# A change to a kernel

A Trainium2 kernel in raw Bass. Each change is traced through the code before it is run; then its result is given, and at the end why.

## The inputs

From the reference program:

~~~python
D_MODEL = 1024
BATCH = 1
SEQ = 1024
DEPTH = 2
N_MIXERS = 2
RMS_EPS = 1e-6
SB_HEADS = 8
SB_HEAD_DIM = D_MODEL // SB_HEADS
SB_WIDTH = SB_HEADS * SB_HEAD_DIM
Q_BLOCK = 128
HG_HEAD_K = 128
HG_HEADS = D_MODEL // HG_HEAD_K
HG_HEAD_V = D_MODEL // HG_HEADS
HG_KEY_WIDTH = HG_HEADS * HG_HEAD_K
HG_VALUE_WIDTH = HG_HEADS * HG_HEAD_V
CHUNK = 64
kernel_name = "hybrid_stickbreaking_hgrn2_trunk"
_drawn_inputs = setup_inputs
def setup_inputs(seed: int = 0) -> dict:
    key = jax.random.key(seed)
    ks = jax.random.split(key, 12)
    n_a = (DEPTH + 1) // 2
    n_b = DEPTH // 2
    def normal(k, shape, scale):
        return jax.random.normal(k, shape, jnp.float32) * scale
    return {
        "x": normal(ks[0], (BATCH, SEQ, D_MODEL), 1.0),
        "sb_norm": 1.0 + normal(ks[1], (n_a, D_MODEL), 0.02),
        "sb_w_in": normal(ks[2], (n_a, D_MODEL, 4 * SB_WIDTH), D_MODEL ** -0.5),
        "sb_q_gain": 1.0 + normal(ks[3], (n_a, SB_HEAD_DIM), 0.02),
        "sb_k_gain": 1.0 + normal(ks[4], (n_a, SB_HEAD_DIM), 0.02),
        "sb_w_out": normal(ks[5], (n_a, SB_WIDTH, D_MODEL), SB_WIDTH ** -0.5),
        "hg_norm": 1.0 + normal(ks[6], (n_b, D_MODEL), 0.02),
        "hg_w_in": normal(ks[7], (n_b, D_MODEL, 2 * HG_KEY_WIDTH + 2 * HG_VALUE_WIDTH), D_MODEL ** -0.5),
        "hg_o_gain": 1.0 + normal(ks[8], (n_b, HG_HEAD_V), 0.02),
        "hg_w_out": normal(ks[9], (n_b, HG_VALUE_WIDTH, D_MODEL), HG_VALUE_WIDTH ** -0.5),
        "hg_lb_logits": normal(ks[10], (DEPTH, HG_KEY_WIDTH), 0.1),
    }
def setup_inputs(seed=0):
    import zlib
    import numpy as np
    out = dict(_drawn_inputs(seed))
    spreads = {}
    factors = {'sb_norm': 4.118,
     'sb_q_gain': 8.0,
     'sb_k_gain': 8.0,
     'hg_norm': 3.879,
     'hg_o_gain': 5.51,
     'hg_lb_logits': 8.0}
    for name, (base, spread) in spreads.items():
        noise = np.random.default_rng([zlib.crc32(name.encode()), seed]).standard_normal(out[name].shape)
        drawn = base * np.exp(spread * noise) if base else spread * noise
        out[name] = __import__('jax').numpy.asarray(drawn.astype(out[name].dtype))
    for name, factor in factors.items():
        out[name] = (out[name] * factor).astype(out[name].dtype)
    return out
~~~

## The kernel

This version passes the check below. Parts that the changes do not touch are left out, as marked.

~~~python
from contextlib import ExitStack
import concourse.bass as bass
from concourse import mybir
ALU = mybir.AluOpType
ACT = mybir.ActivationFunctionType
AX = mybir.AxisListType
F32 = mybir.dt.float32
F32R = mybir.dt.float32r
I32 = mybir.dt.int32
P = 128
D_MODEL = 1024
SEQ = 1024
KT = D_MODEL // P
TILES = SEQ // P
HEADS = D_MODEL // P
# ... lines 16 to 23 left out
def build_trunk(nc, x, sb_norm, sb_w_in, sb_q_gain, sb_k_gain, sb_w_out,
# ... lines 25 to 32 left out
    with ExitStack() as ctx:
        def sb(name, shape, dt=F32, into=ctx):
            return into.enter_context(nc.sbuf_tensor(name, shape, dt))
        consts = {
            "ident": sb("ident", [P, P]),
# ... lines 38 to 51 left out
        m_in = [sb(f"m_in{i}", [P, HEADS, P]) for i in range(2)]
        row_loaded = [ctx.enter_context(nc.semaphore(f"row_loaded{r}")) for r in range(HEADS)]
        def link(tag, layer):
            def sem(name):
                return ctx.enter_context(nc.semaphore(f"{tag}_{name}"))
# ... lines 57 to 59 left out
                    "w_parts_stored": [sem(f"w_parts_stored{i}") for i in range(2)],
# ... lines 61 to 72 left out
        p_proj = [ctx.enter_context(nc.psum_tensor(f"p_proj{i}", [P, 4, P], F32)) for i in range(2)]
# ... lines 74 to 77 left out
        with ExitStack() as first_layer:
# ... lines 79 to 92 left out
            w_qf_hi = ctx.enter_context(nc.sbuf_tensor("w_qf_hi", [P, KT, 2, P], F32R, side="right"))
# ... lines 94 to 123 left out
        last = act.activation(hi, source, ACT.Copy)
# ... lines 125 to 128 left out
        last = dve.tensor_tensor(lo, source, hi.bitcast(F32), ALU.subtract)
# ... lines 130 to 149 left out
        cols = slice(half * HALF, (half + 1) * HALF)
# ... lines 151 to 186 left out
def load_raw_half(sp, m_in, w_out, link, group, j):
    i, cols = split_rows(j)
    if j >= 2:
        sp.wait_ge(link["w_parts_stored"][i], group * 64 + 32)
    rows = w_out[0][bass.ds((group * 2 + j // 2) * P, P), cols]
    sp.dma_start(flat(m_in[0])[:, cols], rows).then_inc(link["w_raw_loaded"][i], 16)
def split_half_hi(act, m_in, link, group, j):
    i, cols = split_rows(j)
    act.wait_ge(link["w_raw_loaded"][i], (group * 2 + j // 2) * 16 + 16)
    act.activation(flat(m_in[1])[:, cols].bitcast(F32R), flat(m_in[0])[:, cols],
                   ACT.Copy).then_inc(link["w_hi_made"], 1)
def split_half_lo(dve, m_in, link, group, j):
    _, cols = split_rows(j)
    dve.wait_ge(link["w_hi_made"], group * 4 + j + 1)
    dve.tensor_tensor(flat(m_in[0])[:, cols].bitcast(F32R), flat(m_in[0])[:, cols], flat(m_in[1])[:, cols],
                      ALU.subtract).then_inc(link["w_lo_made"], 1)
def store_half(sp, m_in, w_out, link, group, j):
    i, cols = split_rows(j)
    sp.wait_ge(link["w_lo_made"], group * 4 + j + 1)
    for part in range(2):
        sp.dma_start(w_out[1 + part][bass.ds((group * 2 + j // 2) * P, P), cols],
                     flat(m_in[1 - part])[:, cols]).then_inc(link["w_parts_stored"][i], 16)
def split_and_store(sp, m_in, w_out, link, group):
# ... lines 210 to 217 left out
    for i in range(2):
        sp.wait_ge(link["w_parts_stored"][i], group * 64 + 64)
def load_w_out(sp, w_hi, w_lo, w_out, link, r):
    for part, dst in ((1, w_hi), (2, w_lo)):
        sp.dma_start(dst[:, r, :].bitcast(F32), w_out[part][r * P:(r + 1) * P, :]).then_inc(link["row_loaded"][r], 16)
# ... lines 223 to 225 left out
def build_attention(nc, c, small_inputs, x, gain, stage, m_in, link, w_in, w_out, ut_hi, ut_lo,
                    w_qkv_hi, w_qkv_lo, w_gate_hi, w_gate_lo, parts, p_proj, p_pair, mixed, flips):
    Z_UNITS = [1, 1, 1, 1, 2, 2, 2, 2]
    ENDS = [sum(Z_UNITS[:i + 1]) for i in range(TILES)]
    UNITS = ENDS[-1]
    NAT, GATE = TILES, 2
    def unit_blocks(i, u):
        if i == 4:
            return (slice(0, 3), slice(3, 5))[u]
# ... lines 235 to 244 stand in the diff
                           3: [("scores", 0, 5)],
                           4: [("scores", 0, 6)],
                           5: [("scores", 0, 7)],
                           6: [("scores", 1, 0)],
# ... lines 249 to 254 stand in the diff
                          4: [("turn", 0, 5)],
                          5: [("outputs", 0, 2), ("turn", 0, 6)],
                          6: [("turn", 0, 7), ("scores", 1, 1)],
                          7: [("outputs", 1, 0)],
                          8: [("outputs", 1, 1)],
                          9: [("turn", 1, 4), ("scores", 1, 6), ("turn", 1, 5)]}}
    LAST = {"before": {0: [("scores", 0, 7), ("row", 0, 0), ("row", 0, 1), ("outputs", 0, 2), ("mixed", 0, 2),
                           ("turn", 0, 6), ("row", 0, 2), ("head7", 0, 0), ("row", 0, 3), ("row", 0, 4), ("turn", 0, 7),
# ... lines 263 to 272 stand in the diff
        def sb(name, shape, dt=F32):
            return ctx.enter_context(nc.sbuf_tensor("a_" + name, shape, dt))
        def psum(name, shape):
            return ctx.enter_context(nc.psum_tensor("a_" + name, shape, F32))
# ... lines 277 to 287 stand in the diff
        kt_lo = [sb(f"kt_lo{b}", [P, SEQ], F32R) for b in range(2)]
# ... lines 289 to 300 stand in the diff
        x_sum_sq = [sb(f"x_sum_sq{i}", [P, 1]) for i in range(2)]
        x_mean_sq = [sb(f"x_mean_sq{i}", [P, 1]) for i in range(2)]
        x_inv_rms = [sb(f"x_inv_rms{i}", [P, 1]) for i in range(2)]
# ... lines 304 to 310 stand in the diff
        second_loaded = sem("second_loaded")
        first_hi_ready = sem("first_hi_ready")
        first_ready = sem("first_ready")
# ... lines 314 to 317 left out
        sums_ready = sem("sums_ready")
# ... lines 319 to 326 left out
        z_done = sem("z_done")
        sigmoids_ready = sem("sigmoids_ready")
        scan_done = sem("scan_done")
# ... lines 330 to 336 stand in the diff
        o_done = sem("o_done")
        o_gated = sem("o_gated")
        o_stored = link["stored"]
# ... lines 340 to 348 left out
        normed_ready = sem("normed_ready")
        x_turned = sem("x_turned")
        ut_hi_ready = sem("ut_hi_ready")
# ... lines 352 to 361 stand in the diff
                        if what == "turn":
                            for u in range(Z_UNITS[tile]):
                                events.append(("w", first_head + d, ENDS[tile] - Z_UNITS[tile] + u))
            return events
        turn_alone = {event: at for at, event in enumerate(turn_events(FIRST, True, 0))}
        turn_of = {event: at for at, event in enumerate(turn_events(PLAIN, True, 0))}
# ... lines 368 to 377 left out
        def heads(eng, step):
# ... lines 379 to 383 left out
            step(HEADS - 3, 1, PLAIN, True)
            step(HEADS - 2, 0, SQUEEZED, True)
            step(HEADS - 1, 1, LAST, False)
        def known_first(h):
            return isinstance(h, int) and h <= 0
        def splits_rows(h):
# ... lines 390 to 395 stand in the diff
            return bank[:, 0:blocks, :].rearrange("p s (g i) -> p g s i", i=QUARTER)
        block = ctx.enter_context(nc.Block())
        @block.sync
        def _(sp):
            def load_out(r):
                if r < KT - 1:
                    sp.wait_ge(link["rows_free"], r + 1)
                else:
                    sp.wait_ge(proj_done, USES * HEADS)
                load_w_out(sp, ut_hi, ut_lo, w_out, link, r)
            def load(h, p):
                if not known_first(h):
                    sp.wait_ge(w_ready[p], h)
                load_columns(sp, stage, w_in, h, p).then_inc(w_loaded[p], 16)
            def carry(h, j):
                sp.wait_ge(flipped, TILES * h + j + 1)
# ... lines 412 to 441 stand in the diff
                             gated[b][:, :]).then_inc(o_stored, 16)
            def load_x(i):
                if i >= 2:
                    sp.wait_ge(normed_ready, 2 * (i - 1))
                sp.dma_start(x_tile[i % 2][:, :], x[i * P:(i + 1) * P, :]).then_inc(x_loaded[i % 2], 16)
            load_x(0)
            sp.dma_start(gain_rows, gain[0:1, :].to_broadcast([P, D_MODEL])).then_inc(gain_loaded, 16)
# ... lines 449 to 463 left out
            load(1, 3)
            sp.dma_start(c["o_gain"][:, :], small_inputs["o_gain"].rearrange("a d -> d a"),
                         allow_slow_non_contiguous=True).then_inc(small_loaded, 16)
            for layer in range(2):
# ... lines 468 to 482 stand in the diff
            store(HEADS - 2, 0)
            for p in (2, 3):
                sp.wait_ge(w_ready[p], HEADS)
# ... lines 486 to 492 left out
        def _(act):
            def split_hi(h, p):
                if not known_first(h):
                    act.wait_ge(proj_done, USES * (h - 1) + (NAT if p < 3 else USES))
                act.wait_ge(w_loaded[p], 16 * h + 16)
                dst = w_qkv_hi[:, :, p, :] if p < 3 else w_gate_hi[:, :, :]
                act.activation(dst, stage[p][:, :, :], ACT.Copy).then_inc(w_hi_ready[p], 1)
            def load(h, p):
                act.wait_ge(w_ready[p], h)
                load_columns(act, stage, w_in, h, p).then_inc(w_loaded[p], 16)
            def split_hi_half(p, u):
# ... lines 504 to 507 left out
                act.activation(w_qkv_hi[:, 4 * u:4 * u + 4, p, :], stage[p][:, 4 * u:4 * u + 4, :],
                               ACT.Copy).then_inc((first_hi_ready, w_hi_ready[p])[u], 1)
# ... lines 510 to 517 left out
            def stream_hi(i, halves=range(2)):
                for half in halves:
                    use = 2 * i + half
                    act.wait_ge(x_turned, use + 1)
                    act.activation(ut_hi[:, 4 * half:4 * half + 4, i * P:(i + 1) * P],
                                   p_z[use % 3][:, :].rearrange("p (a b) -> p a b", a=4),
                                   ACT.Copy).then_inc(ut_hi_ready, 1)
            def sigmoids(h, b, i):
                for u in range(Z_UNITS[i]):
                    blocks = unit_blocks(i, u)
                    width = (blocks.stop - blocks.start) * P
                    unit = ENDS[i] - Z_UNITS[i] + u
                    act.wait_ge(z_done, UNITS * h + unit + 1)
                    if u == 0:
                        act.wait_ge(rms_ready, TILES * h + i + 1)
# ... lines 533 to 538 stand in the diff
                            act.wait_ge(weights_turned, turned_units(h - 1, ENDS[i + 6]))
# ... lines 540 to 549 stand in the diff
                    elif what == "turn":
                        for u in range(Z_UNITS[tile]):
# ... lines 552 to 568 stand in the diff
                act.activation(parts["last_hi"][:, 4 * part:4 * part + 4, :],
                               gated[b][:, part * HALF:(part + 1) * HALF].rearrange("p (a b) -> p a b", b=P),
                               ACT.Copy).then_inc(link["last_hi_ready"], 1)
            def copy_weights(h, j, u, bank):
                unit = ENDS[j] - Z_UNITS[j] + u
                act.wait_ge(weights_turned, turned_units(h, unit + 1))
                act.wait_ge(o_done, PAIRS * h + j // 2)
                blocks = unit_blocks(j, u)
                act.activation(wt_hi[:, j % 2, :, blocks, :],
                               by_quarter(bank, blocks.stop - blocks.start), ACT.Copy).then_inc(wt_hi_ready, 1)
            def gate_sigmoids(n, nb, i, t):
                act.wait_ge(proj_done, USES * n + i + 1)
                if not (isinstance(n, int) and n < 2):
                    act.wait_ge(o_stored, 16 * (n - 1))
                act.activation(gated[nb][:, t * HALF:(t + 1) * HALF], p_wide[i % 2],
                               ACT.Sigmoid).then_inc(gate_sigmoid, 1)
            def step(h, b, plan, projects):
                n, nb = h + 1, 1 - b
                for i in range(USES):
# ... lines 588 to 595 left out
                    if projects and i >= 3 and i % 2 == 1:
                        m = (i - 3) // 2
                        act.wait_ge(qk_turned, PAIRS * n + m + 1)
                        if known_first(n) and m == 0:
                            act.wait_ge(dve_made, 1)
                        if not (isinstance(n, int) and n < 2):
                            act.wait_ge(z_done, UNITS * (n - 1))
                        bank = turn_bank(plan, ("qk", m))
                        cols = slice(2 * m * P, (2 * m + 2) * P)
                        act.activation(qt_hi[nb][:, cols], bank[:, 0:2, :].rearrange("p a b -> p (a b)"),
# ... lines 606 to 611 stand in the diff
                        if t >= 4 or not known_first(n):
                            act.wait_ge(qk_turned, PAIRS * n + (t - 4) // 2 + 1)
                            act.wait_ge(v_ready, NAT * n + t - 3)
                        act.activation(raw[t % 4][:, :, :],
                                       p_proj[i % 2][:, 0:3, :],
                                       ACT.Copy).then_inc(raw_ready, 1)
# ... lines 618 to 653 left out
        def _(dve):
            def split_lo(h, p):
                if not known_first(h):
                    dve.wait_ge(proj_done, USES * (h - 1) + (NAT if p < 3 else USES))
# ... lines 658 to 660 left out
                dve.tensor_tensor(lo, stage[p][:, :, :], hi.bitcast(F32), ALU.subtract).then_inc(w_ready[p], 1)
            def split_lo_half(p, u):
# ... lines 663 to 666 left out
                dve.tensor_tensor(w_qkv_lo[:, 4 * u:4 * u + 4, p, :], stage[p][:, 4 * u:4 * u + 4, :],
                                  w_qkv_hi[:, 4 * u:4 * u + 4, p, :].bitcast(F32),
                                  ALU.subtract).then_inc((first_ready, w_ready[p])[u], 1)
# ... lines 670 to 681 left out
            def stream_lo(i, halves=range(2)):
                for half in halves:
                    use = 2 * i + half
                    dve.wait_ge(ut_hi_ready, use + 1)
                    part = (slice(None), slice(4 * half, 4 * half + 4), slice(i * P, (i + 1) * P))
                    dve.tensor_tensor(ut_lo[part], p_z[use % 3][:, :].rearrange("p (a b) -> p a b", a=4),
                                      ut_hi[part].bitcast(F32), ALU.subtract).then_inc(ut_ready, 1)
            def weigh(h, i):
                width = (i + 1) * P
                if known_first(h) and i == 0:
                    dve.wait_ge(pool_made, 8)
                dve.wait_ge(sigmoids_ready, UNITS * h + ENDS[i])
                chain = skip[i % 2][:, 0:width + 1][:, ::-1]
# ... lines 695 to 710 stand in the diff
                    head, half = of_head(h, b, d)
                    if what == "scores":
                        weigh(head, tile)
# ... lines 714 to 721 stand in the diff
                        split_mixed_lo(dve, m_in, parts, link, tile)
                    elif what == "head7":
                        last_head_lo(half, tile)
                    elif what == "turn":
                        for u in range(Z_UNITS[tile]):
                            event = w_event(plan, d, ENDS[tile] - Z_UNITS[tile] + u)
                            split_weights(head, tile, u, turn_bank(plan, event))
            def last_head_lo(b, part):
                dve.wait_ge(link["last_hi_ready"], part + 1)
                dve.tensor_tensor(parts["last_lo"][:, 4 * part:4 * part + 4, :],
# ... lines 732 to 742 stand in the diff
                blocks = unit_blocks(j, u)
                dve.tensor_tensor(wt_lo[:, j % 2, :, blocks, :], by_quarter(bank, blocks.stop - blocks.start),
                                  wt_hi[:, j % 2, :, blocks, :].bitcast(F32),
                                  ALU.subtract).then_inc(wt_ready, 1)
            def gate_outputs(h, b, g):
                dve.wait_ge(o_done, PAIRS * h + g + 1)
# ... lines 749 to 758 left out
            def step(h, b, plan, projects):
                n, nb = h + 1, 1 - b
                for i in range(USES):
# ... lines 762 to 770 left out
                    if known_first(n) and i == NAT:
# ... lines 772 to 774 left out
                        dve.tensor_tensor(c["logit_gap"][:, :], c["logits"][:, 1, :], c["logits"][:, 0, :],
                                          ALU.subtract).then_inc(dve_made, 1)
                    attend(h, b, plan, "before", i)
                    if projects and i >= 3 and i % 2 == 1:
                        m = (i - 3) // 2
                        dve.wait_ge(qk_hi_ready, PAIRS * n + m + 1)
                        if not (isinstance(n, int) and n < 2):
                            dve.wait_ge(z_done, UNITS * (n - 1))
                        bank = turn_bank(plan, ("qk", m))
                        cols = slice(2 * m * P, (2 * m + 2) * P)
                        dve.tensor_tensor(qt_lo[nb][:, cols], bank[:, 0:2, :].rearrange("p a b -> p (a b)"),
                                          qt_hi[nb][:, cols].bitcast(F32), ALU.subtract)
                        dve.scalar_tensor_tensor(out=kt_lo[nb][:, cols],
# ... lines 788 to 806 stand in the diff
                                          ALU.subtract).then_inc(v_ready, 1)
                    if projects and i == 3:
                        split_lo(n, 3)
                    if projects and i == 8 and not (isinstance(n, int) and n == HEADS - 1):
# ... lines 811 to 830 left out
        def _(pool):
# ... lines 832 to 841 left out
            pool.memset(c["ident"][:, :], 0.0).then_inc(pool_made, 1)
# ... lines 843 to 848 left out
            for i in range(2):
                pool.memset(skip[i][:, SEQ:SEQ + 1], 1.0).then_inc(pool_made, 1)
            pool.memset(diagonal[:, :], 0.0).then_inc(pool_made, 1)
            rms_of_x(1)
            def step(h, b, plan, projects):
# ... lines 854 to 856 left out
                for i in range(NAT):
                    if known_first(n) and i + 2 < TILES:
                        rms_of_x(i + 2)
                    if known_first(n) and i == NAT - 1:
                        pool.wait_ge(pool_made, 7)
                        pool.tensor_copy(diagonal[:, SEQ - P:SEQ], c["ident"][:, :]).then_inc(pool_made, 1)
                    rms = inv_rms[nb][i]
                    pool.wait_ge(sums_ready, 2 * (NAT * n + i) + 2)
                    if i >= 2 or not known_first(n):
                        pool.wait_ge(rms_ready, NAT * n + i - 1)
                    pool.tensor_tensor(mean_sq[i % 2][:, :], sum_sq[i % 2][:, :], c["head_eps"][:, 0:2],
                                       ALU.add).then_inc(mean_ready, 1)
                    pool.wait_ge(mean_ready, NAT * n + i + 1)
                    if not (isinstance(n, int) and n < 2):
                        pool.wait_ge(sigmoids_ready, UNITS * (n - 1))
                    pool.tensor_tensor(rms[:, 0:2], mean_sq[i % 2][:, :], c["minus_half"][:, 0:2],
                                       ALU.pow).then_inc(k_ready, 1)
                    pool.wait_ge(k_ready, 2 * (NAT * n + i) + 1)
                    pool.tensor_tensor(rms[:, 2:3], rms[:, 0:1], c["minus_one"][:, :], ALU.mult).then_inc(rms_ready, 1)
# ... lines 876 to 882 stand in the diff
        def _(pe):
            def bank_is_read(h, plan, event):
                events = turns_of(plan)
# ... lines 886 to 888 left out
                if at < 2:
                    if plan is not FIRST:
                        pe.wait_ge(qk_ready, PAIRS * (h + 1))
                        if plan is not PLAIN:
                            pe.wait_ge(wt_ready, UNITS * h)
                    return
                before = next(key for key, value in events.items() if value == at - 2)
                if before[0] == "w":
                    pe.wait_ge(wt_ready, UNITS * (h if before[1] == 0 else h + 1) + before[2] + 1)
                else:
                    pe.wait_ge(qk_ready, PAIRS * (h + 1) + before[1] + 1)
# ... lines 900 to 902 left out
            def turn_x(i):
                for half in range(2):
# ... lines 905 to 908 left out
                    for q in range(4):
                        kt = 4 * half + q
                        last = pe.transpose(p_z[use % 3][:, q * P:(q + 1) * P], normed[i % 2][:, kt * P:(kt + 1) * P],
                                            c["ident"][:, :])
                    last.then_inc(x_turned, 1)
            def turn_qk(h, m, plan):
                n = h + 1
                pe.wait_ge(k_ready, 2 * (NAT * n + 2 * m + 2))
                bank_is_read(h, plan, ("qk", m))
# ... lines 918 to 924 stand in the diff
                rows = slice(i * P, (i + 1) * P)
                for u in range(Z_UNITS[i]):
                    blocks = unit_blocks(i, u)
                    width = (blocks.stop - blocks.start) * P
                    unit = ENDS[i] - Z_UNITS[i] + u
                    bank = p_z[unit % 3]
                    if unit >= 3 or not known_first(h):
                        pe.wait_ge(sigmoids_ready, UNITS * h + unit - 2)
# ... lines 933 to 940 left out
            def turn_weights(h, plan, d, j):
                pe.wait_ge(weights_ready, TILES * of_head(h, 0, d)[0] + j + 1)
                for u in range(Z_UNITS[j]):
                    event = w_event(plan, d, ENDS[j] - Z_UNITS[j] + u)
                    bank_is_read(h, plan, event)
                    blocks = unit_blocks(j, u)
                    for s in range(blocks.start, blocks.stop):
                        last = pe.transpose(turn_bank(plan, event)[:, s - blocks.start, :],
# ... lines 949 to 955 stand in the diff
                    elif what == "outputs":
                        outputs(head, half, tile)
                    elif what == "turn":
                        turn_weights(h, plan, d, tile)
                    elif what == "row":
                        if tile == 0 and d == 0:
                            pe.wait_ge(gate_ready, GATE * HEADS)
                        if tile == 0 and d == 1:
                            pe.wait_ge(sigmoids_ready, UNITS * HEADS)
                        multiply_row(pe, (p_proj, p_pair)[d], parts, d, ut_hi, ut_lo, link, tile)
            def outputs(h, b, g):
                pe.wait_ge(wt_ready, UNITS * h + ENDS[2 * g + 1])
                pe.wait_ge(v_ready, NAT * h + 2 * g + 2)
                if g >= 1 or not known_first(h):
                    pe.wait_ge(o_gated, PAIRS * h + g)
# ... lines 971 to 978 left out
                last.then_inc(o_done, 1)
            def project_first():
                bank = p_proj[0][:, 0:3, :].rearrange("p a b -> p (a b)")
# ... lines 982 to 1005 left out
            def step(h, b, plan, projects):
                n, nb = h + 1, 1 - b
                for i in range(USES):
# ... lines 1009 to 1011 left out
                    if projects:
                        kind, t = projection(plan, i)
                        if i >= 2:
                            before, which = projection(plan, i - 2)
                            if before == "qkv":
                                pe.wait_ge(raw_ready, NAT * n + which + 1)
# ... lines 1018 to 1031 left out
                        for kt in range(KT):
                            if known_first(n) and i < TILES and kt == KT // 2:
                                pe.wait_ge(ut_ready, 2 * i + 2)
                            if i >= 3 and i % 2 == 1 and kt == (KT - 2 if plan is SQUEEZED and i == 9 else 2):
# ... lines 1036 to 1041 stand in the diff
                                                    ut_hi[:, kt, rows], ut_lo[:, kt, rows],
                                                    w_qkv_hi[:, kt, :, :].rearrange("p a b -> p (a b)"),
                                                    w_qkv_lo[:, kt, :, :].rearrange("p a b -> p (a b)"),
                                                    kt == 0, kt == KT - 1)
# ... lines 1046 to 1061 left out
def build_output_projection(nc, tag, c, stage, m_in, link, mixed, w_hi, w_lo, residual, dst,
# ... lines 1063 to 1068 left out
    with ExitStack() as ctx:
        def sb(name, shape, dt=F32):
            return ctx.enter_context(nc.sbuf_tensor(f"{tag}_{name}", shape, dt))
        def sem(name):
            return ctx.enter_context(nc.semaphore(f"{tag}_{name}"))
# ... lines 1074 to 1076 left out
        if gain is not None:
            gain_rows = sb("gain_rows", [P, D_MODEL])
            normed = [sb(f"normed{i}", [P, D_MODEL]) for i in range(2)]
            squares = normed
# ... lines 1081 to 1277 left out
def build_hgrn(nc, c, stage, m_in, link, w, w_in, w_out, ut_hi, ut_lo,
               w_qf_hi, w_qf_lo, w_ig_hi, w_ig_lo, parts, p_proj, p_pair, mixed, residual):
    L = len(LEVELS)
    MASKED = L - 1
    SPLIT_AT = [3, 4, 6, 7]
    HALVES = SEQ // 2
    USES = 8
    BLOCK = 32
    PARTIALS = SEQ // BLOCK
    with ExitStack() as ctx:
        def sb(name, shape, dt=F32):
            return ctx.enter_context(nc.sbuf_tensor("g_" + name, shape, dt))
        def psum(name, shape):
            return ctx.enter_context(nc.psum_tensor("g_" + name, shape, F32))
        def sem(name):
            return ctx.enter_context(nc.semaphore("g_" + name))
# ... lines 1294 to 1303 left out
        scores = [rows[:, :].rearrange("p (m t) -> p m t", m=TILES) for rows in score_rows]
# ... lines 1305 to 1315 left out
        squares = [k_turned[:, i, :] for i in range(2)]
# ... lines 1317 to 1348 left out
        o_done = sem("o_done")
        o_ready = sem("o_ready")
        sums_ready = sem("sums_ready")
# ... lines 1352 to 1378 left out
        def known_first(h):
            return isinstance(h, int) and h <= 0
# ... lines 1381 to 1392 left out
        def _(sp):
# ... lines 1394 to 1399 left out
            def load(h, p):
# ... lines 1401 to 1403 left out
            def store(h):
                sp.wait_ge(out_ready, 2 * h + 2)
                sp.dma_start(mixed[bass.ds(h, 1), :, :].rearrange("o p s -> p (o s)"),
                             out_turned[:, :]).then_inc(out_stored, 16)
# ... lines 1408 to 1432 left out
        def _(act):
            def split_hi(h, p):
# ... lines 1435 to 1437 left out
                dst = (w_qf_hi if p < 2 else w_ig_hi)[:, :, p % 2, :]
# ... lines 1439 to 1444 left out
            def place_last(h, b):
                act.wait_ge(level_placed, MASKED * h + MASKED)
                act.wait_ge(level_done, L * h + L)
                bank = level_bank(L - 1)[:, :].rearrange("p (m t) -> p m t", m=TILES)
# ... lines 1449 to 1540 left out
        def _(dve):
# ... lines 1542 to 1606 left out
            def place(h, b, level):
                half = LEVELS[level]
                bank = level_bank(level)
# ... lines 1610 to 1640 left out
            def states(h, b, banks):
                for m in range(TILES - 1):
                    bank = banks[m // 4][:, m % 4, :]
# ... lines 1644 to 1653 left out
            def outputs(h, b):
# ... lines 1655 to 1773 left out
            dve.tensor_reduce(same_half[:, :], c["ident"][:, :].rearrange("p (n j) -> p n j", j=P // 2), AX.X,
                              ALU.add).then_inc(folds, 1)
# ... lines 1776 to 1816 left out
        def _(pe):
            def multiply_level(h, level):
# ... lines 1819 to 1823 left out
                bank = level_bank(level)[:, :].rearrange("p (e m t) -> p e m t", e=2, m=TILES // 2)
# ... lines 1825 to 1855 left out
            def mix_values(h, b):
                pe.wait_ge(last_placed, h + 1)
                pe.wait_ge(chunk_ready, h + 1)
                for u in range(2):
                    for m in range(4 * u, 4 * u + 4):
                        dst = p_misc[u][:, m % 4, :]
# ... lines 1862 to 2015 left out
~~~

## The check

Each version is built for the chip and then run in the instruction-level simulator with its race detector on. The run must end, and the outputs must be finite and agree with the reference within bounds. A version can fail by a data race, a semaphore race, a deadlock, NaN or inf, wrong values, a read of memory that it has not written, or a refusal by the build. The simulator fills memory that was never written with NaN and refuses most reads of bytes that still belong to an earlier tile.

## Change 1, to the kernel above

~~~diff
--- before.py
+++ after.py
@@ -235,10 +235,12 @@
         return slice(4 * u, min(4 * u + 4, i + 1))
     USES = NAT + GATE
     PAIRS = TILES // 2
-    FIRST = {"before": {}, "after": {}}
-    PLAIN = {"before": {i: ([("settle", 0, i - 2)] if i >= 2 else []) +
-                        ([("scores", 0, i)] if i < TILES else []) for i in range(USES)},
-             "after": {i: [("outputs", 0, (i - 3) // 2)] for i in range(3, USES, 2)}}
+    FIRST = {"before": {}, "mid": {}, "after": {}}
+    PLAIN = {"before": {i: [("scores", 0, i)] for i in range(TILES)},
+             "mid": {i: ([("outputs", 0, i // 2 - 2)] if i >= 4 and i % 2 == 0 else []) +
+                        ([("settle", 0, i - 2)] if i >= 2 else [("outputs", -1, PAIRS - 1)] if i == 0 else [])
+                     for i in range(USES)},
+             "after": {}}
     SQUEEZED = {"before": {0: [("scores", 0, 0), ("scores", 0, 1)],
                            1: [("turn", 0, 0), ("turn", 0, 1), ("scores", 0, 2), ("scores", 0, 3)],
                            2: [("turn", 0, 2), ("turn", 0, 3), ("scores", 0, 4)],
@@ -249,6 +251,7 @@
                            7: [("scores", 1, 2), ("turn", 1, 0), ("outputs", 0, 3), ("turn", 1, 1), ("scores", 1, 3)],
                            8: [("turn", 1, 2), ("turn", 1, 3), ("scores", 1, 4), ("scores", 1, 5)],
                            9: [("mixed", 0, 0), ("mixed", 0, 1)]},
+                "mid": {0: [("outputs", -1, PAIRS - 1)]},
                 "after": {1: [("outputs", 0, 0)],
                           2: [("outputs", 0, 1)],
                           3: [("turn", 0, 4)],
@@ -263,10 +266,12 @@
                            ("row", 0, 5), ("outputs", 0, 3), ("head7", 0, 1), ("mixed", 0, 3),
                            ("row", 0, 6)] +
                           [("row", 1, r) for r in range(HEADS - 1)]},
-            "after": {}}
+            "mid": {}, "after": {}}
     IN_ORDER = [("qkv", i) for i in range(NAT)] + [("gate", half) for half in range(GATE)]
     GATE_EARLY = IN_ORDER[:6] + [("gate", 0), ("qkv", 6), ("qkv", 7), ("gate", 1)]
-    SPLIT_AT = [1, 2, 3, 4]
+    SPLIT_AT = [1, 2, 4, 5]
+    OUTPUTS_AT = KT // 2
+    SPLITS_AFTER = {1: ("store", 0), 2: ("load", 2), 3: ("store", 1), 4: ("load", 3), 5: ("store", 2), 6: ("store", 3)}
     QUARTER = P // 4
     CARRIED = HEADS - 2
     with ExitStack() as ctx:
@@ -277,11 +282,9 @@
         def sem(name):
             return ctx.enter_context(nc.semaphore("a_" + name))
         raw = [sb(f"raw{i}", [P, 3, P]) for i in range(4)]
-        squares = [sb(f"squares{i}", [P, P]) for i in range(2)]
         sum_sq = [sb(f"sum_sq{i}", [P, 2]) for i in range(2)]
         mean_sq = [sb(f"mean_sq{i}", [P, 2]) for i in range(2)]
         inv_rms = [[sb(f"inv_rms{b}_{i}", [P, 3]) for i in range(TILES)] for b in range(2)]
-        k_scaled = [sb(f"k_scaled{i}", [P, P]) for i in range(4)]
         qt_hi = [sb(f"qt_hi{b}", [P, SEQ], F32R) for b in range(2)]
         qt_lo = [sb(f"qt_lo{b}", [P, SEQ], F32R) for b in range(2)]
         kt_hi = [sb(f"kt_hi{b}", [P, SEQ], F32R) for b in range(2)]
@@ -289,12 +292,12 @@
         v_hi = [sb(f"v_hi{b}", [P, TILES, P], F32R) for b in range(2)]
         v_lo = [sb(f"v_lo{b}", [P, TILES, P], F32R) for b in range(2)]
         gated = [sb(f"gated{b}", [P, SEQ]) for b in range(2)]
-        beta = [sb(f"beta{i}", [P, SEQ]) for i in range(2)]
+        beta = [sb(f"beta{i}", [P, (SEQ, SEQ, 6 * P)[i]]) for i in range(3)]
         skip = [sb(f"skip{i}", [P, SEQ + 1]) for i in range(2)]
         wt_hi = sb("wt_hi", [P, 2, 4, TILES, QUARTER], F32R)
         wt_lo = sb("wt_lo", [P, 2, 4, TILES, QUARTER], F32R)
         diagonal = sb("diagonal", [P, SEQ + 1])
-        x_tile = beta
+        x_tile = beta[0:2]
         normed = skip
         x_squares = m_in[0][:, :, :].rearrange("p a b -> p (a b)")
         gain_rows = m_in[1][:, :, :].rearrange("p a b -> p (a b)")
@@ -304,7 +307,9 @@
         p_wide = [bank[:, :, :].rearrange("p a b -> p (a b)") for bank in p_proj]
         p_z = [flat(bank) for bank in p_pair] + [psum("p_z2", [P, HALF])[:, :]]
         p_turn = [psum(f"p_turn{i}", [P, 4, P]) for i in range(2)]
-        p_o = psum("p_o", [P, 2, P])
+        p_both = psum("p_o", [P, 4, P])
+        p_o = p_both[:, 0:2, :]
+        p_squares = p_both[:, 2:4, :]
         w_loaded = [sem(f"w_loaded{p}") for p in range(4)]
         w_hi_ready = [sem(f"w_hi_ready{p}") for p in range(4)]
         w_ready = [sem(f"w_ready{p}") for p in range(4)]
@@ -330,7 +335,7 @@
         weights_ready = sem("weights_ready")
         flipped = sem("flipped")
         flip_stored = [sem(f"flip_stored{i}") for i in range(2)]
-        carried = [sem(f"carried{i}") for i in range(2)]
+        carried = [sem(f"carried{i}") for i in range(3)]
         weights_turned = sem("weights_turned")
         wt_hi_ready = sem("wt_hi_ready")
         wt_ready = sem("wt_ready")
@@ -352,10 +357,12 @@
         ut_ready = sem("ut_ready")
         def of_head(h, b, d):
             return (h, b) if d == 0 else (h + d, 1 - b)
+        def of_plan(plan, when, h, i):
+            return [entry for entry in plan[when].get(i, []) if entry[1] >= 0 or not known_first(h)]
         def turn_events(plan, projects, first_head):
             events = []
             for i in range(USES):
-                for when in ("before", "after"):
+                for when in ("before", "mid", "after"):
                     if when == "after" and projects and i >= 3 and i % 2 == 1:
                         events.append(("qk", (i - 3) // 2))
                     for what, d, tile in plan[when].get(i, []):
@@ -390,6 +397,13 @@
             return not isinstance(h, int)
         def is_carried(h):
             return not isinstance(h, int) or h < CARRIED
+        def weights_of(h, i):
+            return beta[i % 3] if is_carried(h) else beta[i % 2]
+        def flipped_blocks(h, i):
+            run = (i + 1) * QUARTER
+            return weights_of(h, i)[:, 0:4 * run].rearrange("p (g r) -> p g r", g=4)
+        def slot_of(t, i):
+            return t[:, i % 2, :, 0:i + 1, :].rearrange("p g s i -> p g (s i)")
         def turned_units(h, unit):
             return UNITS * (h - CARRIED) + unit
         def by_quarter(bank, blocks):
@@ -412,30 +426,27 @@
                 run = (j + 1) * QUARTER
                 sp.dma_start(flips[j, :, 0:4 * run], skip[j % 2][:, 0:4 * run]).then_inc(flip_stored[j % 2], 16)
                 sp.wait_ge(flip_stored[j % 2], 16 * (PAIRS * h + j // 2 + 1))
-                if j >= 2 or not known_first(h):
-                    sp.wait_ge(o_done, PAIRS * h + j // 2)
                 for c in range(4):
-                    dst = wt_lo[c * QUARTER:(c + 1) * QUARTER, j % 2, :, 0:j + 1, :].bitcast(F32)
-                    sp.dma_start(dst.rearrange("p g s i -> p g (s i)"),
+                    sp.dma_start(flipped_blocks(h, j)[c * QUARTER:(c + 1) * QUARTER, :, :],
                                  flips[j, :, c * run:(c + 1) * run].rearrange("(g p) r -> p g r", g=4)
-                                 ).then_inc(carried[j % 2], 16)
-            def carry_and_split(h, group):
-                load_raw_half(sp, m_in, w_out, link, group, 0)
-                load_raw_half(sp, m_in, w_out, link, group, 1)
-                carry(h, 0)
-                carry(h, 1)
-                store_half(sp, m_in, w_out, link, group, 0)
-                load_raw_half(sp, m_in, w_out, link, group, 2)
-                store_half(sp, m_in, w_out, link, group, 1)
-                load_raw_half(sp, m_in, w_out, link, group, 3)
-                carry(h, 2)
-                store_half(sp, m_in, w_out, link, group, 2)
-                carry(h, 3)
-                store_half(sp, m_in, w_out, link, group, 3)
-                for j in range(4, TILES):
+                                 ).then_inc(carried[j % 3], 16)
+            def carry_all(h, b, group, previous=None):
+                if group is not None:
+                    for i in range(2):
+                        load_raw_half(sp, m_in, w_out, link, group, i)
+                for j in range(TILES):
+                    if group is not None and j == TILES - 1:
+                        for i in range(2):
+                            sp.wait_ge(link["w_parts_stored"][i], group * 64 + 64)
                     carry(h, j)
-                for i in range(2):
-                    sp.wait_ge(link["w_parts_stored"][i], group * 64 + 64)
+                    if j == 0 and previous is not None:
+                        store(previous, 1 - b)
+                    if group is not None and j in SPLITS_AFTER:
+                        what, part = SPLITS_AFTER[j]
+                        if what == "load":
+                            load_raw_half(sp, m_in, w_out, link, group, part)
+                        else:
+                            store_half(sp, m_in, w_out, link, group, part)
             def store(h, b):
                 sp.wait_ge(o_gated, PAIRS * h + PAIRS)
                 sp.dma_start(mixed[bass.ds(h, 1), :, :].rearrange("o p s -> p (o s)"),
@@ -468,15 +479,11 @@
                 sp.dma_start(c["logits"][:, layer, :],
                              small_inputs["logits"][layer].rearrange("(h d) -> d h", d=P),
                              allow_slow_non_contiguous=True).then_inc(small_loaded, 16)
-            for j in range(TILES):
-                carry(0, j)
-            store(0, 0)
+            carry_all(0, 0, None)
             with sp.Fori(0, 2) as pair:
                 for b in (1, 0):
-                    carry_and_split(pair * 2 + 2 - b, pair * 2 + 1 - b)
-                    store(pair * 2 + 2 - b, b)
-            for j in range(TILES):
-                carry(HEADS - 3, j)
+                    carry_all(pair * 2 + 2 - b, b, pair * 2 + 1 - b, pair * 2 + 1 - b)
+            carry_all(HEADS - 3, 1, None, HEADS - 4)
             store(HEADS - 3, 1)
             for k in range(2):
                 load_mixed_early(sp, m_in, mixed, link, k)
@@ -533,6 +540,12 @@
                         if is_carried(h) or h == CARRIED and i < 2:
                             if i >= 2 or not known_first(h):
                                 act.wait_ge(flip_stored[i % 2], 16 * (PAIRS * h + i // 2))
+                            if not is_carried(h):
+                                act.wait_ge(wt_ready, UNITS * (h - 1) + ENDS[6 + i])
+                            elif i >= 3:
+                                act.wait_ge(wt_ready, UNITS * h + ENDS[i - 3])
+                            elif not known_first(h):
+                                act.wait_ge(wt_ready, UNITS * (h - 1) + ENDS[(6, 7, 5)[i]])
                         elif i >= 2:
                             act.wait_ge(weights_turned, turned_units(h, ENDS[i - 2]))
                         else:
@@ -540,10 +553,10 @@
                     cols = slice(blocks.start * P, blocks.stop * P)
                     act.activation(skip[i % 2][:, cols], p_z[unit % 3][:, 0:width], ACT.Sigmoid,
                                    scale=inv_rms[b][i][:, 2:3])
-                    act.activation(beta[i % 2][:, cols], p_z[unit % 3][:, 0:width], ACT.Sigmoid,
+                    act.activation(weights_of(h, i)[:, cols], p_z[unit % 3][:, 0:width], ACT.Sigmoid,
                                    scale=inv_rms[b][i][:, 0:1]).then_inc(sigmoids_ready, 1)
             def attend(h, b, plan, when, i):
-                for what, d, tile in plan[when].get(i, []):
+                for what, d, tile in of_plan(plan, when, h, i):
                     head, half = of_head(h, b, d)
                     if what == "scores":
                         sigmoids(head, half, tile)
@@ -552,17 +565,16 @@
                             event = w_event(plan, d, ENDS[tile] - Z_UNITS[tile] + u)
                             copy_weights(head, tile, u, turn_bank(plan, event))
                     elif what == "settle":
-                        for u in range(Z_UNITS[tile]):
-                            settle_weights(head, tile, u)
+                        settle_weights(head, tile)
                     elif what == "mixed":
                         split_mixed_hi(act, m_in, parts, link, tile)
                     elif what == "head7":
                         last_head_hi(half, tile)
-            def settle_weights(h, j, u):
-                act.wait_ge(carried[j % 2], 64 * (PAIRS * h + j // 2 + 1))
-                blocks = unit_blocks(j, u)
-                act.activation(wt_hi[:, j % 2, :, blocks, :], wt_lo[:, j % 2, :, blocks, :].bitcast(F32),
-                               ACT.Copy).then_inc(wt_hi_ready, 1)
+            def settle_weights(h, j):
+                act.wait_ge(carried[j % 3], 64 * ((3, 3, 2)[j % 3] * h + j // 3 + 1))
+                if j >= 2 or not known_first(h):
+                    act.wait_ge(o_done, PAIRS * h + j // 2)
+                act.activation(slot_of(wt_hi, j), flipped_blocks(h, j), ACT.Copy).then_inc(wt_hi_ready, Z_UNITS[j])
             def last_head_hi(b, part):
                 act.wait_ge(proj_done, USES * HEADS)
                 act.wait_ge(o_gated, PAIRS * (HEADS - 1) + 2 * part + 2)
@@ -606,6 +618,7 @@
                                        ACT.Copy)
                         act.activation(kt_hi[nb][:, cols], bank[:, 2:4, :].rearrange("p a b -> p (a b)"),
                                        ACT.Copy, scale=c["qk_gain"][:, 0:1]).then_inc(qk_hi_ready, 1)
+                    attend(h, b, plan, "mid", i)
                     kind, t = projection(plan, i)
                     if projects and kind == "qkv":
                         act.wait_ge(proj_done, USES * n + i + 1)
@@ -695,16 +708,17 @@
                 dve.tensor_tensor_scan(chain, chain, diagonal[:, SEQ - width:SEQ + 1][:, ::-1], 0.0, ALU.mult,
                                        ALU.add).then_inc(scan_done, 1)
                 dve.wait_ge(scan_done, TILES * h + i + 1)
-                dve.tensor_tensor(beta[i % 2][:, 0:width], beta[i % 2][:, 0:width],
+                weights = weights_of(h, i)[:, 0:width]
+                dve.tensor_tensor(weights, weights,
                                   skip[i % 2][:, 1:width + 1], ALU.mult).then_inc(weights_ready, 1)
             def flip(h, i):
                 width = (i + 1) * P
                 dve.wait_ge(weights_ready, TILES * h + i + 1)
                 dve.transpose(skip[i % 2][:, 0:width].rearrange("p (c s i) -> p s c i", c=4, i=QUARTER),
-                              beta[i % 2][:, 0:width].rearrange("p (s c i) -> p s c i", c=4, i=QUARTER)
+                              weights_of(h, i)[:, 0:width].rearrange("p (s c i) -> p s c i", c=4, i=QUARTER)
                               ).then_inc(flipped, 1)
             def attend(h, b, plan, when, i):
-                order = plan[when].get(i, [])
+                order = of_plan(plan, when, h, i)
                 if plan is SQUEEZED and when == "after" and i == USES - 1:
                     order = [("turn", 1, 4), ("turn", 1, 5), ("scores", 1, 6)]
                 for what, d, tile in order:
@@ -714,8 +728,7 @@
                         if plan is PLAIN:
                             flip(head, tile)
                     elif what == "settle":
-                        for u in range(Z_UNITS[tile]):
-                            refine_weights(head, tile, u)
+                        refine_weights(head, tile)
                     elif what == "outputs":
                         gate_outputs(head, half, tile)
                     elif what == "mixed":
@@ -732,11 +745,10 @@
                                   gated[b][:, part * HALF:(part + 1) * HALF].rearrange("p (a b) -> p a b", b=P),
                                   parts["last_hi"][:, 4 * part:4 * part + 4, :].bitcast(F32),
                                   ALU.subtract).then_inc(link["last_ready"], 1)
-            def refine_weights(h, j, u):
-                dve.wait_ge(wt_hi_ready, UNITS * h + ENDS[j] - Z_UNITS[j] + u + 1)
-                part = (slice(None), j % 2, slice(None), unit_blocks(j, u), slice(None))
-                dve.tensor_tensor(wt_lo[part], wt_lo[part].bitcast(F32), wt_hi[part].bitcast(F32),
-                                  ALU.subtract).then_inc(wt_ready, 1)
+            def refine_weights(h, j):
+                dve.wait_ge(wt_hi_ready, UNITS * h + ENDS[j])
+                dve.tensor_tensor(slot_of(wt_lo, j), flipped_blocks(h, j), slot_of(wt_hi, j).bitcast(F32),
+                                  ALU.subtract).then_inc(wt_ready, Z_UNITS[j])
             def split_weights(h, j, u, bank):
                 dve.wait_ge(wt_hi_ready, UNITS * h + ENDS[j] - Z_UNITS[j] + u + 1)
                 dve.wait_ge(o_done, PAIRS * h + j // 2)
@@ -788,19 +800,20 @@
                                                  in0=bank[:, 2:4, :].rearrange("p a b -> p (a b)"),
                                                  scalar=c["qk_gain"][:, 0:1], in1=kt_hi[nb][:, cols].bitcast(F32),
                                                  op0=ALU.mult, op1=ALU.subtract).then_inc(qk_ready, 1)
+                    attend(h, b, plan, "mid", i)
                     kind, t = projection(plan, i)
                     if projects and kind == "qkv":
                         dve.wait_ge(raw_ready, NAT * n + t + 1)
                         if t >= 2 or not known_first(n):
                             dve.wait_ge(mean_ready, NAT * n + t - 1)
+                        if not (isinstance(n, int) and n < 2):
+                            dve.wait_ge(o_done, PAIRS * (n - 1))
                         if t >= 1 or not known_first(n):
                             dve.wait_ge(sums_ready, 2 * (NAT * n + t))
                         for part in range(2):
-                            dve.tensor_tensor_reduce(squares[part][:, :], raw[t % 4][:, part, :],
+                            dve.tensor_tensor_reduce(p_squares[:, part, :], raw[t % 4][:, part, :],
                                                      raw[t % 4][:, part, :], 1.0, 0.0, ALU.mult, ALU.add,
                                                      sum_sq[t % 2][:, part:part + 1]).then_inc(sums_ready, 1)
-                        if not (isinstance(n, int) and n < 2):
-                            dve.wait_ge(o_done, PAIRS * (n - 1))
                         dve.tensor_copy(v_hi[nb][:, t, :], raw[t % 4][:, 2, :]).then_inc(v_hi_ready, 1)
                         dve.wait_ge(v_hi_ready, NAT * n + t + 1)
                         dve.tensor_tensor(v_lo[nb][:, t, :], raw[t % 4][:, 2, :], v_hi[nb][:, t, :].bitcast(F32),
@@ -876,7 +889,7 @@
                     pool.wait_ge(raw_ready, NAT * n + i + 1)
                     if i >= 4 or not known_first(n):
                         pool.wait_ge(qk_turned, PAIRS * n + (i - 4) // 2 + 1)
-                    pool.tensor_tensor(k_scaled[i % 4][:, :], raw[i % 4][:, 1, :], rms[:, 1:2].to_broadcast([P, P]),
+                    pool.tensor_tensor(raw[i % 4][:, 1, :], raw[i % 4][:, 1, :], rms[:, 1:2].to_broadcast([P, P]),
                                        ALU.mult).then_inc(k_ready, 1)
             heads(pool, step)
         @block.tensor
@@ -918,7 +931,7 @@
                 bank = turn_bank(plan, ("qk", m))
                 for t in range(2):
                     pe.transpose(bank[:, t, :], raw[(2 * m + t) % 4][:, 0, :], c["ident"][:, :])
-                    last = pe.transpose(bank[:, 2 + t, :], k_scaled[(2 * m + t) % 4][:, :], c["ident"][:, :])
+                    last = pe.transpose(bank[:, 2 + t, :], raw[(2 * m + t) % 4][:, 1, :], c["ident"][:, :])
                 last.then_inc(qk_turned, 1)
             def scores(h, b, i):
                 pe.wait_ge(qk_ready, PAIRS * h + i // 2 + 1)
@@ -949,7 +962,7 @@
                                             beta[j % 2][:, s * P:(s + 1) * P], c["ident"][:, :])
                     last.then_inc(weights_turned, 1)
             def attend(h, b, plan, when, i):
-                for what, d, tile in plan[when].get(i, []):
+                for what, d, tile in of_plan(plan, when, h, i):
                     head, half = of_head(h, b, d)
                     if what == "scores":
                         scores(head, half, tile)
@@ -1036,6 +1049,8 @@
                                 turn_qk(h, (i - 3) // 2, plan)
                             if known_first(n) and i + 1 < TILES and kt == KT // 2:
                                 turn_x(i + 1)
+                            if kt == OUTPUTS_AT:
+                                attend(h, b, plan, "mid", i)
                             if kind == "qkv":
                                 rows = slice(t * P, (t + 1) * P)
                                 last = matmul_exact(pe, p_proj[i % 2][:, 0:3, :].rearrange("p a b -> p (a b)"),
~~~

### Trace

1. The diff in order:
 - Plans gain "mid". PLAIN outputs move to mid of even trips 4, 6, 8 and to trip 0 of the next step. SQUEEZED gains mid 0.
 - SPLIT_AT changes; OUTPUTS_AT = 4 and SPLITS_AFTER are new.
 - SBUF `squares` and `k_scaled` go. `beta` gets a third buffer of 6*P columns, and `x_tile` becomes `beta[0:2]`.
 - `p_o` becomes `p_both[:, 0:2, :]`, with `p_squares = p_both[:, 2:4, :]`.
 - `carried` goes from two to three semaphores. New helpers: `of_plan`, `weights_of`, `flipped_blocks`, `slot_of`.
 - SP carries into `beta` instead of `wt_lo`; the head's store is folded into `carry_all`.
 - ACT sigmoids gain `wt_ready` waits; settle and refine work per tile.
 - DVE writes squares to PSUM, and its `o_done` wait moves ahead of them.
 - Pool scales `raw[i % 4][:, 1, :]` in place; PE transposes it from there.
 - PE calls attend "mid" at kt == 4.

2. Size and index of `beta`. With i % 3, buffer 2 serves tiles 2 and 5, and tile 5 needs 6*P columns, which fit. Tiles 6 and 7 use buffers 0 and 1, at SEQ. `flipped_blocks` covers 4*(i+1)*32 = (i+1)*128 columns. Uncarried heads use i % 2, both full width. Closed.

3. Could a sigmoid overwrite weights still to be settled? Tile i >= 3 waits `wt_ready, UNITS * h + ENDS[i - 3]`. Tiles 0, 1, 2 of a later head wait for tiles 6, 7, 5 of the previous head, the last users of those buffers. Head CARRIED's tiles 0 and 1 wait for ENDS[6] and ENDS[7] of head 5. Closed.

4. Do the `carried` counts hold? Each carry posts 4 DMAs of 16, so 64. Tile 5 of head h is the second of two uses of semaphore 2, and the wait is 64*(2h + 2). Tile 6 is the third of three: 64*(3h + 3). Can a later carry post early on the same semaphore? Carry j+3 needs `flipped`, hence sigmoids of j+3, hence `wt_ready` for tile j, which follows its settle. Closed.

5. Is there a cycle? `settle_weights(h, 2)` at mid 4 waits `o_done` = 4h + 1. That is outputs(0) at PE's mid 4, which needs tile 1, settled at mid 3. `settle(0)` of a later head waits o_done 4h, given at mid 0. On SP, the store of the previous head follows carry(0); the last gating sits at DVE's mid 0, after flip(0) in "before". Raw half 2 loads after carry 2, half 3 after carry 4, ahead of splits at trips 4 and 5. No cycle appears in the printed lines.

6. Is the in-place scale of raw safe? Pool waits `sums_ready, 2 * (NAT * n + i) + 2` before it, so both squares have read the part. PE's `turn_qk` waits `k_ready, 2 * (NAT * n + 2 * m + 2)`, after both scales. ACT's refill at t >= 4 waits `qk_turned`. Closed.

7. Are the new operands legal? `p_squares` is an fp32 PSUM output of a VectorE instruction whose tensor inputs are SBUF. The Trainium skill's PSUM page allows VectorE 4-byte writes. Shape [P, 4, P] fp32 is 2048 bytes, one bank. Legal, and one bank as before.

8. That bank now holds two users: PE writes `p_o` in `outputs`, and DVE writes `p_squares`. The PSUM page states that two engines on one bank and quadrant at once collide, even at disjoint columns. Both cover 128 partitions, so each pair has to be ordered. Is it?

9. PLAIN, trip 0: outputs(-1, 3) on PE. DVE's mid 0 gates it after `o_done`, and squares follow. Ordered. Even trip 4: DVE gates outputs(0) at mid 4, then writes squares of t = 4. Ordered.

10. PLAIN, odd trip 3 against PE's outputs(0) at trip 4. DVE's order at trip 3 is weigh, flip, qk, `refine_weights(h, 1)`, then squares of t = 3. PE's outputs waits `wt_ready, UNITS * h + ENDS[2 * g + 1]` = 12h + 2, which `refine_weights(h, 1)` supplies just before the squares.
 The other waits: `v_ready, NAT * h + 2` belongs to the already projected head; `o_gated, PAIRS * h` comes from mid 0. `raw_ready` before projection 4 covers t = 2 and comes from ACT. `turn_qk(0)` at trip 3 waits k_ready for tiles 0 and 1, hence squares 0 and 1 only. `sigmoids_ready` comes from ACT.
 So the squares of t = 3 have no edge to outputs(0). In the other direction, DVE at trip 3 waits only `o_done, PAIRS * (n - 1)` = 4h, the previous head. Trips 5 and 7 against outputs(1) and outputs(2) repeat this. Half a projection of distance in time is not an order.

11. SQUEEZED has it more plainly. "after" 1 holds ("outputs", 0, 0), and PE reaches it behind its projection work, by the event order in `turn_events`. DVE meets its "after" entry, the gating, later than the squares of t = 1 in its step. Outputs(0) needs tiles 0 and 1, turned in "before" 1, so its `wt_ready` predates those squares. Squares of t = 1 wait `raw_ready`, `mean_ready`, `sums_ready` and o_done for the previous head. None of these waits for outputs(0), and outputs(0) waits for none of the squares. "after" 2, outputs(0, 1), meets the squares of t = 2 in the same way, with a longer run of matmuls.

12. Lines 971 to 978 and 1018 to 1031 are left out; the printed waits at the head of `outputs` are `wt_ready`, `v_ready` and `o_gated`, none tied to these squares. Before the change the squares were in SBUF, so nothing printed needed such an edge.

13. Weighing: space, counts, waits and buffer lifetimes close. The shared bank does not: PE's `outputs` and DVE's `p_squares` writes are unordered in every PLAIN step with outputs, and in the SQUEEZED step. First met is trip 4 of the first PLAIN step. The addresses are disjoint, so values would be right if the timing kept the writes apart; the forecast is a PSUM bank conflict reported as a data race.

Verdict before the run: it fails with a data race (chance of passing: 17 in 100).

### Result

The version failed with a data race.

~~~text
PsumBankConflict: PSUM bank conflict (core 0): PE WRITE(a_p_o) and the earlier DVE WRITE(a_p_o) both use PSUM bank 7, partitions 0-31, and nothing orders them: the earlier instruction is DVE instruction #134 and engine PE is only synchronized with DVE instructions through #131.
Prior Instruction I-2160 : DVE TENSOR_TENSOR_REDUCE out=[dt.float32@a_p_o_set+384:[[512, 128], [1, 128]], dt.float32@a_sum_sq1_set+1:[[2, 128], [1, 1]]] in=[dt.float32@a_raw3_set+128:[[384, 128], [1, 128]], dt.float32@a_raw3_set+128:[[384, 128], [1, 128]], 0, 1] isa_opcode=174 verify=True op_name=TENSOR_TENSOR_REDUCE rd1_en=True subdim=0 shape=CustomDveShape.TTSS imm2=0.0 row=1 perf_max=0 stateful=False 
Current Instruction I-4624 :  PE Matmult wait:S[a_v_ready]>=2 out=[dt.float32@a_p_o_set:[[512, 128], [1, 256]]] in=[dt.float32r@a_wt_hi_set:[[2048, 128], [256, 8], [1, 32]], dt.float32r@a_v_hi0_set:[[1024, 128], [1, 128]]] start_tensor_calc=True stop_tensor_calc=False tile_size=(128, 128) tile_position=(0, 0) 
~~~

## Trying a fix

Step 10: `a_raw3`, offset 128 and `a_sum_sq1` make DVE #134 the key square of t = 3; `a_v_ready` >= 2 makes PE head 0's `outputs(0)`, ordered only through #131. Step 11 is the same slip. Each `outputs` must wait for every square preceding its gating.

~~~diff
--- before.py
+++ after.py
@@ -968,4 +968,7 @@
                         scores(head, half, tile)
                     elif what == "outputs":
+                        trips = 0 if plan is LAST else i + (1 if when == "after" else 0)
+                        squared = len([k for k in range(trips) if projection(plan, k)[0] == "qkv"])
+                        pe.wait_ge(sums_ready, 2 * (NAT * (h + 1) + squared))
                         outputs(head, half, tile)
                     elif what == "turn":
~~~

PE now waits for every square that DVE issues before gating the same outputs; later squares follow that gating and its `o_done` wait. The count skips gate trips, and LAST uses the finished total 128. For "after" entries PE waits on its own trip's projection, so a cycle is possible if that entry sits ahead of `proj_done` in the left-out lines. Nothing printed suggests it. A second fault hidden behind the first is the larger risk. Chance of passing: 77 in 100.

The patched version passed the check.

The run confirms that ordering PE's `outputs` after the earlier squares clears the report and that no deadlock follows; the patched version was not run on a chip. It cures the fault and keeps the squares in PSUM, giving up the overlap of `outputs` with those squares. At trip 0 and in LAST the wait repeats an order that `wt_ready` already gives. The forecast's doubt about "after" rested on left-out lines. No hunk of change 1 was tested alone. The names in the report would fit t = 7 as well; t = 3 follows because head 0's squares of t = 7 come before the refine of tile 1 on DVE, and head 1's come after the gating of `outputs(0)`.

## Why change 1 failed

The deciding rule is the PSUM page's: two engines on one bank and quadrant need an order, even at different columns. Before the change the squares lay in SBUF, so no such edge was needed. A run on a chip could be harmed: when such accesses overlap in time, the page measured the error `PSUM_COLLISION` and mostly dropped VectorE writes. The dropped writes would be scratch here, since no printed line reads `p_squares`; the error would remain. Whether these accesses overlap on a chip was not tried.

The trace in hindsight. The trace's forecast was right, and step 10 decided it. Its counts hold when recounted: `wt_ready` 12h + 2 is 2 for h = 0, and trips 5 and 7 repeat the pattern.

Step 11's SQUEEZED conflict was not reported by itself, since the run stopped at the first one, and it rests partly on left-out lines placing PE's "after" entries. The patched version waits there too. Step 5's trips for the splits also rest on left-out lines. The first result settles step 12's doubt: no unseen line orders the pair.

To carry over. When a change moves a scratch output into the free columns of a PSUM bank that another engine reads or writes, check each pair of accesses by bank and quadrant for an order, direct or through a chain of waits, and see whether the scratch write comes after the increment that releases the other engine.
